# A change to a kernel

A Trainium2 kernel in Tile for eight cores. Each change is traced through the code before it is run; then its result is given, and at the end why.

## The inputs

From the reference program:

~~~python
D_MODEL = 1024
BATCH = 1
SEQ = 256
DEPTH = 1
GRID_W = 64
CTX_LEN = 256
DA_HEADS = 4
DA_QK_DIM = 64
DA_V_DIM = 2 * DA_QK_DIM
DA_WIDTH = DA_HEADS * DA_V_DIM
Q_BLOCK = 128
ROPE_THETA = 10000.0
ROPE_FREQS = DA_QK_DIM // 4
HY_WIDTH = D_MODEL // 2
HY_EMB_DIM = 33
HY_BANDS = (HY_EMB_DIM - 1) // 2
HY_FILTER_WIDTH = 64
HY_DECAY_TARGET = 1e-2
HY_FAST_DECAY = 0.3
HY_SLOW_DECAY = 1.5
N_EXPERTS = 32
TOP_K = 4
D_FF_EXPERT = D_MODEL
SWIGLU_LIMIT = 7.0
SWIGLU_ALPHA = 1.702
EXPERT_BLOCK = 256
EPS = 1e-6
Q_COLS = DA_HEADS * 2 * DA_QK_DIM
K_COLS = DA_HEADS * 2 * DA_QK_DIM
V_COLS = DA_WIDTH
HY_COLS = 3 * HY_WIDTH
GATE_COLS = 2 * D_MODEL
IN_COLS = Q_COLS + K_COLS + V_COLS + HY_COLS + GATE_COLS
IN_SPLITS = (Q_COLS, Q_COLS + K_COLS, Q_COLS + K_COLS + V_COLS, Q_COLS + K_COLS + V_COLS + HY_COLS)
kernel_name = "hybrid_diffattn_hyena_moe_dit_block"
~~~

The reference program's inputs, by name, type and shape, before any split over the cores:

~~~text
x: bfloat16 [1, 256, 1024]
c: bfloat16 [1, 1024]
ctx: bfloat16 [1, 256, 1024]
c_ctx: bfloat16 [1024]
ada_w: bfloat16 [1, 1024, 6144]
ada_b: bfloat16 [1, 6144]
norm1_g: bfloat16 [1, 1024]
norm2_g: bfloat16 [1, 1024]
w_in: bfloat16 [1, 1024, 5120]
b_in: bfloat16 [1, 5120]
q_norm_g: bfloat16 [1, 64]
k_norm_g: bfloat16 [1, 64]
lambda_q1: bfloat16 [1, 64]
lambda_k1: bfloat16 [1, 64]
lambda_q2: bfloat16 [1, 64]
lambda_k2: bfloat16 [1, 64]
subln_g: bfloat16 [1, 128]
conv_w: bfloat16 [1, 3, 1536]
conv_b: bfloat16 [1, 1536]
filt_w1: bfloat16 [1, 33, 64]
filt_b1: bfloat16 [1, 64]
filt_w2: bfloat16 [1, 64, 64]
filt_b2: bfloat16 [1, 64]
filt_w3: bfloat16 [1, 64, 64]
filt_b3: bfloat16 [1, 64]
filt_w4: bfloat16 [1, 64, 1024]
filt_freq: bfloat16 [1, 64]
hyena_bias: bfloat16 [1, 512]
w_up_a: bfloat16 [1, 512, 1024]
w_up_b: bfloat16 [1, 512, 1024]
w_out: bfloat16 [1, 1024, 1024]
router_w: bfloat16 [1, 1024, 32]
router_b: bfloat16 [1, 32]
exp_w1: bfloat16 [1, 32, 1024, 2048]
exp_b1: bfloat16 [1, 32, 2048]
exp_w2: bfloat16 [1, 32, 1024, 1024]
exp_b2: bfloat16 [1, 32, 1024]
~~~

## The kernel

This version passes the check below. Parts that the changes do not touch are left out, as marked.

~~~python
import math
from contextlib import ExitStack
import numpy as np
import concourse.bass as bass
import concourse.tile as tile
from concourse import mybir
F32 = mybir.dt.float32
BF = mybir.dt.bfloat16
ACT = mybir.ActivationFunctionType
OP = mybir.AluOpType
AX = mybir.AxisListType
RG = [list(range(8))]
C8 = ("core_a", "core_b", "hbm")
EPS = 1e-6
CAP = 64
DEPTH = 4
CHUNKS = [(0, 512), (512, 512)]
WBUFS = 5
WBUFS2 = 3
def input_shard_spec():
    return {
        "c": (None, C8),
        "c_ctx": (C8,),
        "ada_w": (None, C8, None),
        "w_up_a": (None, None, C8),
        "w_up_b": (None, None, C8),
        "w_out": (None, C8, None),
        "exp_w1": (None, C8, None, None),
        "exp_b1": (None, C8, None),
        "exp_w2": (None, C8, None, None),
        "exp_b2": (None, C8, None),
    }
def _bf(a):
    import ml_dtypes
    return np.ascontiguousarray(a, dtype=np.float32).astype(ml_dtypes.bfloat16)
def _const_rope():
    p = np.arange(128)
    freqs = 10000.0 ** (-np.arange(16) / 16.0)
    t = np.arange(256)
    pos = np.where(((p % 64) // 32 == 0)[:, None], (t // 64)[None, :], (t % 64)[None, :])
    ang = pos * freqs[p % 16][:, None]
    return np.concatenate([np.cos(ang), np.sin(ang)], 1).astype(np.float32)
def _const_bf():
    p = np.arange(128)
    upper = (p[:, None] < p[None, :]).astype(float)
    iota = np.tile(np.arange(CAP)[None, :], (128, 1))
    sel16 = (p[:, None] % 16 == np.arange(16)[None, :]).astype(float)
    s = np.arange(256)
    w = 2 * math.pi * (s[None, :] + 0.5) / 512.0
    ang = s[:, None] * w
    tabs = []
    for m in (np.cos(ang), np.sin(ang), np.cos(ang).T, np.sin(ang).T):
        tabs.append(m.reshape(2, 128, 256).transpose(1, 0, 2).reshape(128, 512))
    sel4 = np.zeros((128, 256))
    for e in range(4):
        sel4[e, e * 64 : (e + 1) * 64] = 1.0
    blk = (p[:, None] // 64 == p[None, :] // 64).astype(float)
    perm = np.zeros((128, 128))
    for m in range(128):
        if (m % 32) < 16:
            perm[m + 16, m] = -1.0
        else:
            perm[m - 16, m] = 1.0
    return _bf(np.concatenate([upper, iota, sel16, sel4, blk, perm] + tabs, 1))
def _const_filter():
    L = 256
    t = np.linspace(0.0, 1.0, L)[:, None]
    w = 2.0 * math.pi * np.arange(L)[:, None] / L
    f = np.linspace(1e-4, 15, 16)
    z = np.concatenate([t, np.cos(f * w), -np.sin(f * w)], axis=-1)
    zt = np.ascontiguousarray(z.T).astype(np.float32)
    deltas = np.abs(np.linspace(math.log(1e-2) / 1.5, math.log(1e-2) / 0.3, 512))
    decay = np.exp(-t * deltas).astype(np.float32)
    return zt, decay
def kernel(tc, ins, outs):
    nc = tc.nc
    V, S, G, T = nc.vector, nc.scalar, nc.gpsimd, nc.tensor
    out = outs[0]
    zt_np, decay_np = _const_filter()
    ident_d = nc.inline_tensor(_bf(np.eye(128)), name="constident")
    zt_d = nc.inline_tensor(zt_np, name="constzt")
    cf_d = nc.inline_tensor(_const_rope(), name="constrope")
    cb_d = nc.inline_tensor(_const_bf(), name="constb")
    decay_d = nc.inline_tensor(decay_np, name="constdecay")
    pid_v = nc.vector.partition_id()
    pid_g = nc.gpsimd.partition_id()
    pid_t = nc.tensor.partition_id()
    stack = ExitStack()
    persist = stack.enter_context(tc.sbuf_pool(name="persist", bufs=1))
    wp = stack.enter_context(tc.sbuf_pool(name="wp", bufs=WBUFS))
    psp = stack.enter_context(tc.psum_pool(name="ps", bufs=8))
    def ps(shape, dt=F32):
        return psp.tile(shape, dt, tag="ps", name="ps")
    def order(later, *earlier, cls=mybir.DependencyClass.NoSync):
        for e in earlier:
            tc.add_manual_dep(
                later.ins,
                e.ins.name,
                mybir.DependencyInfo(cls, mybir.DependencyReason.DATA),
                reason="engine order",
            )
        return later
    bulk = []
    def bulk_piece(o, i):
        d = nc.sync.dma_start(out=o, in_=i)
        if len(bulk) >= DEPTH:
            tc.add_manual_dep(
                d.ins,
                bulk[-DEPTH].ins.name,
                mybir.DependencyInfo(mybir.DependencyClass.Sync, mybir.DependencyReason.DATA),
                reason="bulk loads leave room for exchanges",
            )
        bulk.append(d)
    slots = [wp] * WBUFS
    w1t = {}
    w2t = {}
    def load_w1(e, hf):
        t = slots.pop(0).tile([128, 8, 1024], BF, tag="w", name=f"w1_{e}_{hf}")
        for k in range(8):
            bulk_piece(t[:, k, :], ins["exp_w1"][0, e, k * 128 : (k + 1) * 128, hf * 1024 : (hf + 1) * 1024])
        w1t[e, hf] = t
    def load_w2_pair():
        ts = [slots.pop(0).tile([128, 8, 1024], BF, tag="w", name=f"w2_{e}") for e in (2, 3)]
        for lo, w in CHUNKS:
            kk_ = 1024 // w
            for k in range(0, 8, kk_):
                for j in range(2):
                    src = ins["exp_w2"][0, 2 + j, k * 128 : (k + kk_) * 128, lo : lo + w]
                    bulk_piece(ts[j][:, k : k + kk_, lo : lo + w], src.rearrange("(k p) n -> p k n", p=128))
        w2t[2], w2t[3] = ts
    def load_w2(e):
        t = slots.pop(0).tile([128, 8, 1024], BF, tag="w", name=f"w2_{e}")
        for k in range(8):
            bulk_piece(t[:, k, :], ins["exp_w2"][0, e, k * 128 : (k + 1) * 128, :])
        w2t[e] = t
    loads = [lambda e=e, h=h: load_w1(e, h) for e in (0, 1) for h in (0, 1)]
    loads += [lambda: load_w2(0), lambda: load_w2(1)]
    loads += [lambda e=e, h=h: load_w1(e, h) for e in (2, 3) for h in (0, 1)]
    loads += [load_w2_pair]
    next_load = [0]
    def load_more():
        if next_load[0] < len(loads):
            loads[next_load[0]]()
            next_load[0] += 1
    identb = persist.tile([128, 128], BF, name="identb")[:]
    cb = persist.tile([128, 720], BF, name="cb")
    upper = cb[:, 0:128]
    iota = cb[:, 128:192]
    sel16 = cb[:, 192:208]
    sel4 = cb[:, 208:464]
    onesb = persist.tile([128, 128], BF, name="onesb")[:]
    onesf = persist.tile([128, 128], F32, name="onesf")
    identf = persist.tile([128, 128], F32, name="identf")
    epsc = persist.tile([128, 1], F32, name="epsc")
    negh = persist.tile([128, 1], F32, name="negh")
    A2 = persist.tile([128, 8], F32, name="A2")
    sh2 = persist.tile([128, 8], F32, name="sh2")
    g1h = persist.tile([128, 8], F32, name="g1h")
    g2h = persist.tile([128, 8], F32, name="g2h")
    wrA = persist.tile([128, 8, 32], F32, name="wrA")
    lb = persist.tile([32, 32], F32, name="lb")
    xw = persist.tile([128, 8, 32], F32, name="xw")
    xwb = persist.tile([128, 8, 2, 2, 16], BF, name="xwb")
    uTb = persist.tile([128, 8, 32], BF, name="uTb")
    sq2 = persist.tile([128, 8, 32], F32, name="sq2")
    hs = persist.tile([32, 1024], BF, name="hs")
    H = persist.tile([128, 2, 1024], BF, tag="H", name="H")
    Wg = persist.tile([128, 2, 4], F32, name="Wg")
    early_cm = tc.sbuf_pool(name="early", bufs=1)
    E = early_cm.__enter__()
    def tiny(o, i):
        nc.sync.dma_start(out=o, in_=i)
    vec = E.tile([128, 2, 128], BF, name="vec")
    V.memset(vec[:], 0.0)
    ccol = E.tile([128, 2], BF, name="ccol")
    adaw0 = E.tile([128, 2048], BF, tag="a0", name="adaw0")
    zt = E.tile([33, 256], F32, tag="u", name="zt")
    nc.scalar.dma_start(out=ccol[:, 0:1], in_=ins["c"].rearrange("o p -> p o"))
    nc.scalar.dma_start(out=ccol[:, 1:2], in_=ins["c_ctx"].rearrange("(p o) -> p o", o=1))
    for i in range(2):
        bulk_piece(adaw0[:, i * 1024 : (i + 1) * 1024], ins["ada_w"][0, :, i * 1024 : (i + 1) * 1024])
    nc.scalar.dma_start(out=identb, in_=ident_d[:, :])
    q = nc.gpsimd
    q.dma_start(out=vec[88:89, 0, 0:64], in_=ins["filt_b1"][:, :])
    q.dma_start(out=vec[89:90, 0, 0:64], in_=ins["filt_b2"][:, :])
    q.dma_start(out=vec[90:91, 0, 0:64], in_=ins["filt_b3"][:, :])
    q.dma_start(out=vec[91:92, 0, 0:64], in_=ins["filt_freq"][:, :])
    q.dma_start(out=vec[0:48, 0, :], in_=ins["ada_b"].rearrange("o (m p) -> (o m) p", p=128))
    q.dma_start(out=vec[48:56, 0, :], in_=ins["norm1_g"].rearrange("o (m p) -> (o m) p", p=128))
    X4 = E.tile([128, 4, 1024], BF, tag="X", name="X4")
    fw1b = E.tile([33, 64], BF, name="fw1b")
    fwb = E.tile([64, 2, 64], BF, name="fwb")
    for i in range(4):
        bulk_piece(X4[:, i, :], (ins["x"], ins["ctx"])[i // 2][0, (i % 2) * 128 : (i % 2 + 1) * 128, :])
        if i == 0:
            tiny(fw1b[:], ins["filt_w1"][0])
            tiny(zt[:], zt_d[:, :])
    pid_s = nc.sync.partition_id()
    WI = ins["w_in"]
    BI = ins["b_in"]
    hd_s = (pid_s // 2) * 128
    wqkv = E.tile([128, 3, 8, 128], BF, tag="wqkv", name="wqkv")
    fw4b = E.tile([64, 2, 64], BF, name="fw4b")
    cf = E.tile([128, 512], F32, name="cf")
    adaw1 = E.tile([128, 4096], BF, name="adaw1")
    decay = E.tile([128, 2, 64], F32, name="decay")
    why = E.tile([128, 3, 8, 64], BF, tag="why", name="why")
    cdft = E.tile([128, 4, 2, 256], BF, tag="cdft", name="cdft")
    tinies = [(fwb[:, 0, :], ins["filt_w2"][0]), (fwb[:, 1, :], ins["filt_w3"][0])]
    tinies.append((vec[62:65, 1, :], BI.rearrange("o (m p) -> (o m) p", p=512)[0:3, bass.ds(hd_s, 128)]))
    tinies.append((vec[61:62, 1, 0:64], ins["hyena_bias"][:, bass.ds(pid_s * 64, 64)]))
    tinies.append((vec[73:76, 1, 0:64], BI.rearrange("o (m p) -> (o m) p", p=512)[3:6, bass.ds(pid_s * 64, 64)]))
    tinies.append((vec[76:85, 1, 0:64], ins["conv_w"].rearrange("o t (s c) -> (o t s) c", c=512)[:, bass.ds(pid_s * 64, 64)]))
    tinies.append((vec[85:88, 1, 0:64], ins["conv_b"].rearrange("o (s c) -> (o s) c", c=512)[:, bass.ds(pid_s * 64, 64)]))
    tinies.append((vec[56:58, 1, :], BI.rearrange("o (m p) -> (o m) p", p=1024)[3:5, bass.ds(pid_s * 128, 128)]))
    tinies.append((fw4b[:], ins["filt_w4"][0].rearrange("k (s c) -> k s c", s=2)[:, :, bass.ds(pid_s * 64, 64)]))
    tinies.append((decay[:], decay_d[:, bass.ds(pid_s * 64, 64)].rearrange("(a p) c -> p a c", p=128)))
    def big(o, i):
        bulk_piece(o, i)
        if tinies:
            tiny(*tinies.pop(0))
    def ld_qkv(i):
        for h in range(2):
            big(
                wqkv[:, i, 4 * h : 4 * h + 4, :],
                WI[0, 512 * h : 512 * h + 512, bass.ds(hd_s + 512 * i, 128)].rearrange("(k p) n -> p k n", p=128),
            )
# ... lines 228 to 240 left out
    ET = mybir.EngineType
# ... lines 242 to 248 left out
    selv = E.tile([128, 128], BF, name="selv")
    V.memset(selv[:], 0.0)
    V.memset(selv[64:65, :], 1.0)
    rbz = E.tile([128, 32], BF, name="rbz")
    V.memset(rbz[:], 0.0)
    hzz = E.tile([64, 2, 3, 258], F32, name="hzz")
# ... lines 255 to 258 left out
    cfl = E.tile([128, 2], F32, name="cfl")
    cth = E.tile([128, 2], F32, name="cth")
    chl = E.tile([128, 2, 2], BF, name="chl")
# ... lines 262 to 269 left out
    adar = [
        E.tile([128, 8, 32], F32, name="adar0"),
        E.tile([128, 8, 64], F32, name="adar1"),
    ]
    adas = [E.tile([128, n, 2], F32, name=f"adas{n}") for n in adan]
    def ada_part(i):
        n = adan[i]
        adp = ps([128, n, 4])
        for m in range(n):
            T.matmul(adp[:, m, :], lhsT=adaw[i][:, m * 128 : (m + 1) * 128], rhs=chl[:].rearrange("p a b -> p (a b)"), start=True, stop=True)
        adah = E.tile([128, n, 2], F32, name=f"adah{n}")
        V.tensor_copy(adah[:], adp[:, :, 0:2])
        V.tensor_tensor(adas[i][:], adah[:], adp[:, :, 2:4], op=OP.add)
    def ada_exchange(i):
        with tc.collective(replica_groups=RG, shared_outs=[adar[i][:]], sems=1) as cc:
            (r0,) = cc.sems
            inc = cc.remote_dma_broadcast_einops(adar[i][:], adas[i][:].rearrange("p a b -> p (a b)"), remote_sem=r0, repeat="R p f -> S p R f")
            cc.wait_inc(r0, inc, acquire=[adar[i][:]])
# ... lines 288 to 296 left out
    fw1 = E.tile([33, 64], F32, name="fw1")
    fwf = E.tile([64, 2, 64], F32, name="fwf")
    fw4 = E.tile([64, 128], F32, name="fw4")
    frt = E.tile([64, 1], F32, name="frt")
    bfr = E.tile([64, 3], F32, name="bfr")
    hid = E.tile([64, 256], F32, tag="sqc", name="hid")
    arg = E.tile([64, 256], F32, tag="tmpx", name="arg")
    rnd = E.tile([64, 256], F32, tag="rawc", name="rnd")
    MAGIC = 12582912.0
    fps = [None] * 3
    def f_mm(l):
        fps[l] = ps([64, 256])
        if l == 0:
            T.matmul(fps[l][:], lhsT=fw1[:], rhs=zt[:], start=True, stop=True)
        else:
            T.matmul(fps[l][:], lhsT=fwf[:, l - 1, :], rhs=hid[:], start=True, stop=True)
    def f_id(l):
        S.activation(arg[:], fps[l][:], ACT.Identity, scale=frt[:], bias=bfr[:, l : l + 1])
    def f_red(l):
        V.tensor_scalar(rnd[:], arg[:], MAGIC, MAGIC, op0=OP.add, op1=OP.subtract)
        V.tensor_tensor(arg[:], arg[:], rnd[:], op=OP.subtract)
    def f_sin(l):
        S.activation(hid[:], arg[:], ACT.Sin, scale=6.28318)
    ss = E.tile([128, 4], F32, name="ss")
    rs = E.tile([128, 4], F32, name="rs")
    rB = E.tile([128, 512], F32, name="rB")
    junk = E.tile([128, 2, 1024], BF, tag="tw", bufs=3, name="junk")
    sqa = lambda i: S.activation(junk[:, 0], X4[:, i, :], ACT.Square, accum_out=ss[:, i : i + 1])
    xTb = E.tile([128, 8, 512], BF, name="xTb")
    tps = []
    def x_t(k):
        tp = ps([128, 512], BF)
        for i in range(4):
            T.transpose(tp[:, i * 128 : (i + 1) * 128], X4[:, i, k * 128 : (k + 1) * 128], identb)
        tps.append(tp)
    ev = lambda k, c: c(xTb[:, k, :], tps[k][:])
    vtA = E.tile([128, 128], F32, name="vtA")
    vps = ps([128, 128], BF)
    ad0 = E.tile([128, 16, 2], F32, name="ad0")
    A1 = E.tile([128, 8, 2], F32, name="A1")
    shl = E.tile([128, 8, 4], BF, name="shl")
    wq2 = E.tile([128, 2, 8, 128], BF, tag="a0", name="wq2")
    def product(i, g, eng):
        tw = E.tile([128, 8, 128], F32, tag="tw", bufs=3, name="tw")
        eng.tensor_tensor(tw[:], wqkv[:, i], A1[:, :, g : g + 1].broadcast_to([128, 8, 128]), op=OP.mult)
        return tw
# ... lines 343 to 373 left out
    wk2 = E.tile([128, 2, 2, 8, 128], BF, tag="X", name="wk2")
# ... lines 375 to 381 left out
    dr = E.tile([128, 4, 128], F32, tag="kn", name="dr")
# ... lines 383 to 400 left out
    def proj8(o, w, rhs_of, hl):
        for k in range(8):
            T.matmul(o, lhsT=w[:, k, :], rhs=rhs_of(k), start=(hl == 0 and k == 0), stop=(hl == 1 and k == 7))
# ... lines 404 to 416 left out
    vtB = E.tile([128, 128], F32, name="vtB")
# ... lines 418 to 424 left out
    wg = E.tile([128, 2, 8, 128], BF, name="wg")
# ... lines 426 to 431 left out
    wub = E.tile([64, 8, 128], BF, name="wub")
    bulk_piece(wub[:], ins["w_up_b"][0].rearrange("(r c) d -> c r d", c=64))
    wua = E.tile([128, 4, 128], BF, name="wua")
    bulk_piece(wua[:], ins["w_up_a"][0].rearrange("(h e) d -> e h d", e=128))
    wout = E.tile([128, 1024], BF, name="wout")
    bulk_piece(wout[:], ins["w_out"][0])
    wr = E.tile([128, 8, 32], BF, name="wr")
# ... lines 439 to 442 left out
    xm = [E.tile([128, 256], BF, name=f"xm{k}") for k in range(8)]
    def modulated(k):
        xn = E.tile([128, 256], F32, tag="xn", bufs=3, name="xn")
        G.tensor_tensor(xn[:], xTb[:, k, 0:256], rB[:, 0:256], op=OP.mult)
        S.activation(xm[k][:], xn[:], ACT.Identity, scale=A1[:, k, 0:1], bias=ad0[:, k, 0:1])
    for k in range(3):
        modulated(k)
    blkf = E.tile([128, 128], F32, name="blkf")
    V.tensor_copy(blkf[:], cb[:, 464:592])
    permf = E.tile([128, 128], F32, name="permf")
    V.tensor_copy(permf[:], cb[:, 592:720])
    shh = E.tile([128, 2, 2], F32, name="shh")
    shb = E.tile([128, 2, 2], F32, name="shb")
# ... lines 456 to 459 left out
    kn = E.tile([128, 512], F32, tag="kn", name="kn")
    qf = E.tile([128, 128], F32, name="qf")
# ... lines 462 to 465 left out
    class Norm:
        def __init__(self, src, rbs, n, bias, gcol, nm, dst, rope):
            self.src, self.rbs, self.n, self.bias, self.gcol, self.dst, self.rope = src, rbs, n, bias, gcol, dst, rope
            self.tmp = E.tile([128, n], F32, tag="tmp" + nm, name="tmp" + nm)
            self.raw = E.tile([128, n], F32, tag="raw" + nm, name="raw" + nm)
            self.sq = E.tile([128, n], F32, tag="sq" + nm, name="sq" + nm)
        def a(self):
            V.tensor_tensor(self.tmp[:], self.src[:], self.rbs, op=OP.mult)
            S.activation(self.sq[:], self.tmp[:], ACT.Square, bias=self.bias)
            V.tensor_scalar(self.raw[:], self.tmp[:], self.bias, vt[:, self.gcol : self.gcol + 1], op0=OP.add, op1=OP.mult)
        def b(self):
            self.sp = ps([128, self.n])
            T.matmul(self.sp[:], lhsT=blkf[:], rhs=self.sq[:], start=True, stop=True)
            if self.rope is not None:
                self.rp = ps([128, self.n])
                T.matmul(self.rp[:], lhsT=permf[:], rhs=self.raw[:], start=True, stop=True)
                G.tensor_tensor(self.tmp[:], self.raw[:], self.rope[0], op=OP.mult)
        def c(self):
            S.activation(self.sq[:], self.sp[:], ACT.Ln, bias=epsc[:], scale=1.0 / 64)
            S.activation(self.sq[:], self.sq[:], ACT.Exp, scale=-0.5)
        def d(self):
            if self.rope is not None:
                V.tensor_tensor(self.raw[:], self.rp[:], self.rope[1], op=OP.mult)
                V.tensor_tensor(self.raw[:], self.raw[:], self.tmp[:], op=OP.add)
            V.tensor_tensor(self.dst, self.raw[:], self.sq[:], op=OP.mult)
# ... lines 491 to 512 left out
    wv2 = E.tile([128, 8, 128], BF, name="wv2")
# ... lines 514 to 517 left out
    def h_mm(s_):
        hps[s_] = ps([64, 256])
        for k in range(8):
            T.matmul(hps[s_][:], lhsT=why[:, s_, k, :], rhs=xm[k][:], start=(k == 0), stop=(k == 7))
    def h_bias(s_):
        S.activation(hz[:, s_, 1:257], hps[s_][:], ACT.Identity, bias=vt[0:64, 73 + s_ : 74 + s_])
    cw = lambda s_, tap: vt[0:64, 76 + 3 * tap + s_ : 77 + 3 * tap + s_]
    cbias = lambda s_: vt[0:64, 85 + s_ : 86 + s_]
    def h_conv(s_):
        V.tensor_scalar(z[:, s_], hz[:, s_, 1:257], cw(s_, 1), cbias(s_), op0=OP.mult, op1=OP.add)
        V.scalar_tensor_tensor(z[:, s_], hz[:, s_, 0:256], cw(s_, 0), z[:, s_], op0=OP.mult, op1=OP.add)
        V.scalar_tensor_tensor(z[:, s_], hz[:, s_, 2:258], cw(s_, 2), z[:, s_], op0=OP.mult, op1=OP.add)
    def h_conv_pool(s_):
        zt_ = E.tile([64, 256], F32, tag="xn", bufs=3, name="zt_")
        G.tensor_scalar(z[:, s_], hz[:, s_, 1:257], cw(s_, 1), cbias(s_), op0=OP.mult, op1=OP.add)
        for tap in (0, 2):
            G.tensor_scalar(zt_[:], hz[:, s_, tap : tap + 256], cw(s_, tap), None, op0=OP.mult)
            G.tensor_tensor(z[:, s_], z[:, s_], zt_[:], op=OP.add)
# ... lines 536 to 539 left out
    pm = E.tile([128, 2, 512], F32, tag="tw", bufs=3, name="pm")
    sums = E.tile([128, 2], F32, name="sums")
    nmx = E.tile([128, 2], F32, name="nmx")
    sps = [None, None]
    def s_mm(m):
        sps[m] = ps([128, 512])
        T.matmul(sps[m][:], lhsT=qf[m * 64 : (m + 1) * 64, :], rhs=kn[m * 64 : (m + 1) * 64, :], start=True, stop=True)
    def s_max(m):
        V.reduce_max(nmx[:, m : m + 1], sps[m][:], axis=AX.X)
        V.tensor_scalar(nmx[:, m : m + 1], nmx[:, m : m + 1], -0.125, None, op0=OP.mult)
        S.activation(pm[:, m, :], sps[m][:], ACT.Exp, bias=nmx[:, m : m + 1], scale=0.125, accum_out=sums[:, m : m + 1])
    lt = E.tile([64, 2], F32, name="lt")
# ... lines 552 to 566 left out
    vsb = E.tile([128, 4, 128], BF, name="vsb")
    vcs = E.tile([128, 128], F32, name="vcs")
# ... lines 569 to 583 left out
    le = E.tile([128, 2], F32, name="le")
    S.activation(le[:], lps[:], ACT.Exp)
    lam = E.tile([128, 1], F32, name="lam")
    u = E.tile([64, 256], F32, tag="u", name="u")
    ub = E.tile([64, 256], BF, name="ub")
# ... lines 589 to 595 left out
    pc = E.tile([128, 512], BF, tag="tmpx", name="pc")
# ... lines 597 to 600 left out
    ksd = E.tile([128, 2, 2, 64], BF, name="ksd")
    kk = E.tile([128, 2, 2, 64], F32, tag="tmpc", name="kk")
# ... lines 603 to 610 left out
    uT = E.tile([128, 2, 64], BF, name="uT")
# ... lines 612 to 615 left out
    pT = E.tile([128, 4, 128], BF, tag="rawx", name="pT")
# ... lines 617 to 627 left out
    kf = E.tile([128, 2, 2, 64], F32, tag="sqx", name="kf")
    S.mul(kf[:], kfp[:], 1.0 / 256)
    T12 = E.tile([128, 2, 2, 2, 64], F32, tag="tw", bufs=3, name="T12")
    V.tensor_tensor(T12[:, 0], up[:], kf[:, :, 0, :].unsqueeze(2).broadcast_to([128, 2, 2, 64]), op=OP.mult)
    V.tensor_tensor(T12[:, 1], up[:], kf[:, :, 1, :].unsqueeze(2).broadcast_to([128, 2, 2, 64]), op=OP.mult)
    Y = E.tile([128, 2, 2, 64], BF, name="Y")
# ... lines 634 to 638 left out
    so = E.tile([128, 1], F32, name="so")
    jo = E.tile([128, 128], F32, tag="sqq", name="jo")
    S.activation(jo[:], op_[:], ACT.Square, accum_out=so[:])
    ro = E.tile([128, 1], F32, name="ro")
# ... lines 643 to 651 left out
    on = E.tile([128, 128], BF, name="on")
# ... lines 653 to 655 left out
    oaT = E.tile([128, 128], BF, name="oaT")
    V.tensor_scalar(oaT[:], otp[:], vt[:, 58:59], 0.8, op0=OP.mult, op1=OP.mult)
    V.scalar_tensor_tensor(u[:], u[:], vt[0:64, 61:62], yp[:], op0=OP.mult, op1=OP.add)
    obT = E.tile([64, 256], BF, name="obT")
    V.tensor_tensor(obT[:], u[:], z[:, 0], op=OP.mult)
    oag = E.tile([128, 8, 128], BF, tag="kn", name="oag")
    obg = E.tile([64, 8, 256], BF, tag="wqkv", name="obg")
# ... lines 663 to 668 left out
    hb = E.tile([128, 2], F32, name="hb")
    V.tensor_scalar(hb[:], vt[:, 56:58], 0.5, None, op0=OP.mult)
    th = E.tile([128, 2, 256], F32, tag="tw", bufs=3, name="th")
# ... lines 672 to 677 left out
    ad1 = E.tile([128, 32], F32, name="ad1")
# ... lines 679 to 685 left out
    wrf = E.tile([128, 8, 32], F32, tag="rawc", name="wrf")
    V.tensor_copy(wrf[:], wr[:])
    sh2b = E.tile([128, 8, 32], F32, tag="sqc", name="sh2b")
    V.tensor_copy(sh2b[:], sh2[:].unsqueeze(2).broadcast_to([128, 8, 32]))
    xown = E.tile([128, 8, 32], BF, name="xown")
# ... lines 691 to 697 left out
    mab = E.tile([128, 2, 256], F32, tag="T12", name="mab")
    V.scalar_tensor_tensor(mab[:, 0], th[:, 0, :], 1.0, uap[:], op0=OP.add, op1=OP.mult)
    V.scalar_tensor_tensor(mab[:, 1], th[:, 1, :], 1.0, ubp[:], op0=OP.add, op1=OP.mult)
    mg = E.tile([128, 256], BF, name="mg")
    V.tensor_tensor(mg[:], mab[:, 0], mab[:, 1], op=OP.add)
    pt_s = [E.tile([128, 4, 256], BF, name="pt_s0", tag="why"), E.tile([128, 4, 256], BF, name="pt_s1", tag="cdft")]
    pr_all = E.tile([128, 2, 8, 4, 32], BF, tag="X", name="pr")
# ... lines 705 to 732 left out
    L = late
# ... lines 734 to 737 left out
    b1 = L.tile([128, 4, 128], BF, name="b1")
    b2 = L.tile([128, 4, 128], BF, name="b2")
# ... lines 740 to 744 left out
    sqs = persist.tile([128, 32], F32, name="sqs")
# ... lines 746 to 754 left out
    r2 = persist.tile([32, 1], F32, name="r2")
# ... lines 756 to 759 left out
    lg = persist.tile([32, 32], F32, name="lg")
    V.scalar_tensor_tensor(lg[:], lgp[:], r2[:], lb[:], op0=OP.mult, op1=OP.add)
    m8 = persist.tile([32, 8], F32, name="m8")
    V.max(m8[:], lg[:])
    nm = persist.tile([32, 1], F32, name="nm")
    V.tensor_scalar(nm[:], m8[:, 0:1], -1.0, None, op0=OP.mult)
    ex = persist.tile([32, 32], F32, name="ex")
    S.activation(ex[:], lg[:], ACT.Exp, bias=nm[:])
    S.preload_act_table_set("exp_and_others")
    sw = persist.tile([32, 1], F32, name="sw")
    wts = persist.tile([32, 32], F32, name="wts")
# ... lines 771 to 783 left out
    xrow = L.tile([128, 2, 1024], BF, name="xrow")
# ... lines 785 to 793 left out
    b1c = L.tile([128, 4, 16], F32, name="b1c")
# ... lines 795 to 798 left out
    pof = L.tile([128, 2, 1024], BF, name="pof")
    mkb = L.tile([128, 2, 4], BF, name="mkb")
    rk = L.tile([128, 2, 4], F32, name="rk")
    oh = L.tile([128, 2, 4, CAP], BF, name="oh")
    ohw = L.tile([128, 2, 4, CAP], BF, name="ohw")
    xg = L.tile([128, 8, 256], BF, tag="xg", name="xg")
# ... lines 805 to 818 left out
                k = 2 * kh + j
                for a in range(2):
                    T.matmul(gp[:, j, :], lhsT=H[:, a, k * 128 : (k + 1) * 128], rhs=oh[:, a, es].rearrange("p e s -> p (e s)"), start=(a == 0), stop=(a == 1))
            V.tensor_tensor(
                xg[:, 2 * kh : 2 * kh + 2, p_ * 128 : (p_ + 1) * 128],
                gp[:],
                sh2[:, 2 * kh : 2 * kh + 2].unsqueeze(2).broadcast_to([128, 2, 128]),
                op=OP.add,
            )
    gather(0)
    G.memset(pof[:], 0.0)
    while next_load[0] < len(loads):
        load_more()
    acts = []
    def dense(w, rhs, bias, t0, nt, ks, o=None, c0=None):
        c0 = t0 * 128 if c0 is None else c0
        if o is None:
            o = ps([128, nt, CAP])
            T.matmul(o[:], lhsT=bias, rhs=identb[:, t0 : t0 + nt].unsqueeze(2).broadcast_to([128, nt, CAP]), start=True, stop=False)
        for k in ks:
            for t in range(nt):
                T.matmul(o[:, t, :], lhsT=w[:, k, c0 + t * 128 : c0 + (t + 1) * 128], rhs=rhs(k), start=False, stop=(k == 7 and t == nt - 1))
        return o
    def up_proj(e, between=None):
        halves = []
        gt = L.tile([128, 512], F32, tag="gt", name="gt")
        ut = L.tile([128, 512], F32, tag="ut", name="ut")
        sg = L.tile([128, 512], F32, tag="sg", name="sg")
        at = L.tile([128, 8, CAP], BF, tag="at", bufs=4, name="at")
        for hf, o in enumerate((gt, ut)):
            gps = ps([128, 8, CAP])
            for f in range(8):
                for k in range(8):
                    T.matmul(gps[:, f, :], lhsT=w1t[e, hf][:, k, f * 128 : (f + 1) * 128], rhs=xg[:, k, e * CAP : (e + 1) * CAP], start=(k == 0), stop=(k == 7))
            bc = b1c[:, e, hf * 8 : hf * 8 + 8].unsqueeze(2).broadcast_to([128, 8, CAP])
            V.tensor_tensor(o[:].rearrange("p (f s) -> p f s", f=8), gps[:], bc, op=OP.add)
            if hf == 0:
                V.tensor_scalar(gt[:], gt[:], 7.0, None, op0=OP.min)
                S.activation(sg[:], gt[:], ACT.Tanh, scale=0.5 * 1.702)
                if between is not None:
                    between()
                V.scalar_tensor_tensor(sg[:], sg[:], 1.0, gt[:], op0=OP.add, op1=OP.mult)
        V.tensor_scalar(ut[:], ut[:], 7.0, -7.0, op0=OP.min, op1=OP.max)
        V.scalar_tensor_tensor(at[:].rearrange("p f s -> p (f s)"), ut[:], 1.0, sg[:], op0=OP.add, op1=OP.mult)
        acts.append(at)
    def scaled(o, yT, j, t0, nt):
        V.tensor_tensor(yT[:, t0 : t0 + nt, j, :], o[:], g2h[:, t0 : t0 + nt].unsqueeze(2).broadcast_to([128, nt, CAP]), op=OP.mult)
    def rows(yT, y, t0, nt):
        for h, cp in enumerate((S.copy, V.tensor_copy)):
            n2 = nt // 2
            tp = ps([128, n2 * 128], BF)
            for t in range(n2):
                T.transpose(tp[:, t * 128 : (t + 1) * 128], yT[:, t0 + h * n2 + t].rearrange("p j s -> p (j s)"), identb)
            cp(y[:, (t0 + h * n2) * 128 : (t0 + (h + 1) * n2) * 128], tp[:])
    yT = [L.tile([128, 8, 2, CAP], BF, name=f"yT{i}") for i in range(2)]
    ysb = [L.tile([128, 1024], BF, name=f"y{i}") for i in range(2)]
    st = L.tile([128, 2, 256], BF, name="st")
    up_proj(0)
    front_cm.__exit__(None, None, None)
    gather(1)
    V.tensor_tensor(b2[:], b2[:], b2[:], op=OP.add)
    for a in range(2):
        V.tensor_tensor(ohw[:, a], oh[:, a], Wg[:, a, :].unsqueeze(2).broadcast_to([128, 4, CAP]), op=OP.mult)
    cps = ps([1, 4])
    for a in range(2):
        T.matmul(cps[:], lhsT=onesb[:, 0:1], rhs=mkb[:, a, :], start=(a == 0), stop=(a == 1))
    cmx = L.tile([1, 1], F32, name="cmx")
    cmi = L.tile([1, 1], mybir.dt.int32, name="cmi")
    V.reduce_max(cmx[:], cps[:], axis=AX.X)
    V.tensor_copy(cmi[:], cmx[:])
    up_proj(1)
    for j in range(2):
        scaled(dense(w2t[j], lambda k: acts[j][:, k, :], b2[:, j, :], 0, 8, range(8)), yT[0], j, 0, 8)
    REST = 256 - CAP
    parts = [(0, 128), (128, REST - 128)]
    most = nc.values_load(cmi[0:1, 0:1], min_val=0, max_val=256)
    with tc.If(most > CAP):
        ohf = L.tile([128, 2, REST], BF, name="ohf")
        owf = L.tile([128, 2, REST], BF, name="owf")
        rkb = L.tile([128, 2], F32, name="rkb")
        stf = L.tile([128, 2, 256], BF, name="stf")
        xgf = L.tile([128, 8, REST], BF, name="xgf")
        atf = L.tile([128, 8, REST], BF, name="atf")
        yf = L.tile([128, 2, 1024], BF, name="yf")
        def dense_rest(wt, bias, col, rhs):
            o = ps([128, REST])
            T.matmul(o[:], lhsT=bias, rhs=col.broadcast_to([128, REST]), start=True, stop=False)
            for k in range(8):
                T.matmul(o[:], lhsT=wt[:, k, :], rhs=rhs[:, k, :], start=False, stop=(k == 7))
            return o
        with tc.For_i(0, 4) as e:
            ee = bass.ds(e, 1)
            for b in range(REST // CAP):
                V.tensor_scalar(rkb[:], rk[:, :, ee].rearrange("p a e -> p (a e)"), -float(CAP * (b + 1)), None, op0=OP.add)
                V.tensor_tensor(
                    ohf[:, :, b * CAP : (b + 1) * CAP],
                    iota.unsqueeze(1).broadcast_to([128, 2, CAP]),
                    rkb[:].unsqueeze(2).broadcast_to([128, 2, CAP]),
                    op=OP.is_equal,
                )
            V.tensor_tensor(owf[:], ohf[:], Wg[:, :, ee].broadcast_to([128, 2, REST]), op=OP.mult)
            for c, (c0, cw_) in enumerate(parts):
                tp = ps([128, 256], BF)
                for a in range(2):
                    T.transpose(tp[0:cw_, a * 128 : (a + 1) * 128], owf[:, a, c0 : c0 + cw_], identb)
                V.tensor_copy(stf[0:cw_, c, :], tp[0:cw_, :])
            with tc.For_i(0, 8) as k:
                gp = ps([128, REST])
                for a in range(2):
                    T.matmul(gp[:], lhsT=H[:, a, bass.ds(k * 128, 128)], rhs=ohf[:, a, :], start=(a == 0), stop=(a == 1))
                V.tensor_scalar(xgf[:, bass.ds(k, 1), :].rearrange("p a s -> p (a s)"), gp[:], sh2[:, bass.ds(k, 1)], None, op0=OP.add)
            with tc.For_i(0, 8) as f:
                wt2 = [L.tile([128, 8, 128], BF, name=f"wt{i}") for i in range(2)]
                for i in range(2):
                    src = ins["exp_w1"][0, ee, :, bass.ds(f * 128 + i * 1024, 128)]
                    nc.gpsimd.dma_start(out=wt2[i][:], in_=src.rearrange("e (k p) n -> p (e k) n", p=128))
                bias = b1[:, ee, :].rearrange("p e n -> p (e n)")
                og = dense_rest(wt2[0], bias, identb[:, bass.ds(f, 1)], xgf)
                ou = dense_rest(wt2[1], bias, identb[:, bass.ds(f + 8, 1)], xgf)
                gt = L.tile([128, 512], F32, tag="gt", name="gt")[:, 0:REST]
                ut = L.tile([128, 512], F32, tag="ut", name="ut")[:, 0:REST]
                sg = L.tile([128, 512], F32, tag="sg", name="sg")[:, 0:REST]
                V.tensor_scalar(gt, og[:], 7.0, None, op0=OP.min)
                S.activation(sg, gt, ACT.Tanh, scale=0.5 * 1.702)
                V.scalar_tensor_tensor(sg, sg, 1.0, gt, op0=OP.add, op1=OP.mult)
                V.tensor_scalar(ut, ou[:], 7.0, -7.0, op0=OP.min, op1=OP.max)
                V.scalar_tensor_tensor(atf[:, bass.ds(f, 1), :].rearrange("p a s -> p (a s)"), ut, 1.0, sg, op0=OP.add, op1=OP.mult)
            with tc.For_i(0, 8) as t:
                wt = L.tile([128, 8, 128], BF, name="wt0")
                src = ins["exp_w2"][0, ee, :, bass.ds(t * 128, 128)]
                nc.gpsimd.dma_start(out=wt[:], in_=src.rearrange("e (k p) n -> p (e k) n", p=128))
                o = dense_rest(wt, b2[:, ee, :].rearrange("p e n -> p (e n)"), identb[:, bass.ds(t, 1)], atf)
                yTf = L.tile([128, REST], BF, name="yTf")
                V.tensor_scalar(yTf[:], o[:], g2h[:, bass.ds(t, 1)], None, op0=OP.mult)
                for c, (c0, cw_) in enumerate(parts):
                    tp = ps([128, 128], BF)
                    T.transpose(tp[0:cw_, :], yTf[:, c0 : c0 + cw_], identb)
                    V.tensor_copy(yf[0:cw_, c, bass.ds(t * 128, 128)], tp[0:cw_, :])
            for a in range(2):
                for n in range(2):
                    o = ps([128, 512])
                    for c, (c0, cw_) in enumerate(parts):
                        T.matmul(o[:], lhsT=stf[0:cw_, c, a * 128 : (a + 1) * 128], rhs=yf[0:cw_, c, n * 512 : (n + 1) * 512], start=(c == 0), stop=(c == 1))
                    V.tensor_tensor(pof[:, a, n * 512 : (n + 1) * 512], pof[:, a, n * 512 : (n + 1) * 512], o[:], op=OP.add)
    tail_cm = tc.manual_schedule(engines={ET.PE, ET.DVE, ET.Activation, ET.Pool})
    tail_cm.__enter__()
    def pair0():
        rows(yT[0], ysb[0], 0, 8)
        stp = ps([128, 2, 256], BF)
        for pr_ in range(2):
            for a in range(2):
                T.transpose(stp[:, pr_, a * 128 : (a + 1) * 128], ohw[:, a, 2 * pr_ : 2 * pr_ + 2, :].rearrange("p e s -> p (e s)"), identb)
        V.tensor_copy(st[:], stp[:])
    up_proj(2, pair0)
    up_proj(3)
    ov = out[0].rearrange("(r a j) d -> a r j d", r=8, a=2)
    state = [{} for _ in CHUNKS]
    def pieces(c):
        lo, w = CHUNKS[c]
        kb = 1024 // w
        os_ = state[c]["os"] = [None, None]
        for k in range(0, 8, kb):
            for j in range(2):
                os_[j] = dense(w2t[2 + j], lambda k: acts[2 + j][:, k, :], b2[:, 2 + j, :], lo // 128, w // 128, range(k, k + kb), o=os_[j])
            yield
    def base(c):
        lo, w = CHUNKS[c]
        cs = slice(lo, lo + w)
        ops = state[c]["ops"] = []
        for a in range(2):
            op2 = ps([128, w])
            T.matmul(op2[:], lhsT=st[:, 0, a * 128 : (a + 1) * 128], rhs=ysb[0][:, cs], start=True, stop=False)
            T.matmul(op2[:], lhsT=identb, rhs=pof[:, a, cs], start=False, stop=False)
            ops.append(op2)
    def base2(c):
        lo, w = CHUNKS[c]
        state[c]["fp"] = [ps([16, w]) for _ in range(2)]
        for a in range(2):
            T.matmul(state[c]["fp"][a][:], lhsT=sel16, rhs=xrow[:, a, lo : lo + w], start=True, stop=False)
    def scale(c):
        lo, w = CHUNKS[c]
        for j in range(2):
            scaled(state[c]["os"][j], yT[1], j, lo // 128, w // 128)
    def combine(c):
        lo, w = CHUNKS[c]
        cs = slice(lo, lo + w)
        po = L.tile([128, 2, w], BF, tag="po", bufs=2, name="po")
        for a in range(2):
            op2 = state[c]["ops"][a]
            T.matmul(op2[:], lhsT=st[:, 1, a * 128 : (a + 1) * 128], rhs=ysb[1][:, cs], start=False, stop=True)
            (S.copy if a == 0 else V.tensor_copy)(po[:, a, :], op2[:])
        fr = state[c]["fr"] = L.tile([128, 2, w], BF, tag=("gt", "sg", "fr2")[c], name="fr")
        with tc.collective(replica_groups=RG, shared_outs=[fr[:]], sems=1) as cc:
            (r0,) = cc.sems
            inc = cc.remote_dma_broadcast_einops(fr[:], po[:], remote_sem=r0, rearrange="R (S j) a d -> S (R j) a d")
            cc.wait_inc(r0, inc, acquire=[fr[:]])
    def final(c):
        lo, w = CHUNKS[c]
        cs = slice(lo, lo + w)
        fr = state[c]["fr"]
        fo = L.tile([16, 2, w], BF, tag="fo", bufs=2, name="fo")
        for a in range(2):
            fp = state[c]["fp"][a]
            T.matmul(fp[:], lhsT=sel16, rhs=fr[:, a, :], start=False, stop=True)
            (S.copy if a == 0 else V.tensor_copy)(fo[:, a, :], fp[:])
        fc = L.tile([128, 2, w], BF, tag=("ut", "xg", "fc2")[c], name="fc")
        with tc.collective(replica_groups=RG, shared_outs=[fc[:]], sems=1) as cc:
            (r0,) = cc.sems
            inc = cc.remote_dma_broadcast_einops(fc[:], fo[:], remote_sem=r0, repeat="R j a d -> S (R j) a d")
            cc.wait_inc(r0, inc, acquire=[fc[:]])
        nc.sync.dma_start(out=ov[0][:, :, cs], in_=fc[:, 0, :])
        (nc.scalar if c == n_ch - 1 else nc.sync).dma_start(out=ov[1][:, :, cs], in_=fc[:, 1, :])
    n_ch = len(CHUNKS)
    base(0)
    for _ in pieces(0):
        pass
    scale(0)
    for c in range(n_ch):
        lo, w = CHUNKS[c]
        todo = pieces(c + 1) if c + 1 < n_ch else iter(())
        next(todo, None)
        base2(c)
        rows(yT[1], ysb[1], lo // 128, w // 128)
        if c + 1 < n_ch:
            base(c + 1)
        next(todo, None)
        combine(c)
        for _ in todo:
            pass
        if c + 1 < n_ch:
            scale(c + 1)
        if c > 0:
            final(c - 1)
    final(n_ch - 1)
    tail_cm.__exit__(None, None, None)
    stack.close()
~~~

## The check

Each version is built for the chip and then run in the instruction-level simulator with its race detector on. The run must end, and the outputs must be finite and agree with the reference within bounds. A version can fail by a data race, a semaphore race, a deadlock, NaN or inf, wrong values, a read of memory that it has not written, or a refusal by the build. The simulator fills memory that was never written with NaN and refuses most reads of bytes that still belong to an earlier tile. Tile gives a tile its slot at its first write; tiles of one tag take their slots in the order in which the code first writes them, while other ready work may be reordered; a deadlock over slots is found when the kernel is built.

## Change 1, to the kernel above

~~~diff
--- before.py
+++ after.py
@@ -14,7 +14,7 @@
 EPS = 1e-6
 CAP = 64
 DEPTH = 4
-CHUNKS = [(0, 512), (512, 512)]
+CHUNKS = [(0, 512), (512, 256), (768, 256)]
 WBUFS = 5
 WBUFS2 = 3
 def input_shard_spec():
@@ -1016,6 +1016,8 @@
         lo, w = CHUNKS[c]
         cs = slice(lo, lo + w)
         fr = state[c]["fr"]
+        if "fp" not in state[c]:
+            base2(c)
         fo = L.tile([16, 2, w], BF, tag="fo", bufs=2, name="fo")
         for a in range(2):
             fp = state[c]["fp"][a]
@@ -1037,7 +1039,8 @@
         lo, w = CHUNKS[c]
         todo = pieces(c + 1) if c + 1 < n_ch else iter(())
         next(todo, None)
-        base2(c)
+        if c == n_ch - 1:
+            base2(c)
         rows(yT[1], ysb[1], lo // 128, w // 128)
         if c + 1 < n_ch:
             base(c + 1)
~~~

### Trace

1. The hunks.
 - Hunk 1: `CHUNKS` becomes (0,512), (512,256), (768,256). It reaches `load_w2_pair`, `pieces`, `base`, `base2`, `combine`, `final`, tags `fr2` and `fc2`, and the number of collectives.
 - Hunk 2: `final` calls `base2(c)` when `state[c]` has no `fp`; this touches two PSUM tiles, `sel16` and `xrow`.
 - Hunk 3: the loop calls `base2` only for c=2.

2. Is `w2` fully loaded? For w=512, `kk_`=2: four k steps, two experts, 8 DMAs. For w=256, `kk_`=4: two steps, two experts, 4 DMAs each, 8 for the two chunks. The total of 16 equals the old one. Columns 0–511, 512–767 and 768–1023 cover 1024. Source and destination are both [128, 4, 256]. Complete.

3. Does `pieces` cover all k? Chunk 0 has `kb`=2 and four yields. Chunks 1 and 2 have `kb`=4 and two yields, k 0–3 and 4–7. In trip c=0 the first `next` runs k 0–3 of chunk 1, the second k 4–7, and `for _ in todo` only finishes the generator, so `scale(1)` follows both. Chunk 2 has `t0`=6, `nt`=2, `c0`=768; its bias rhs is `identb[:, 6:8]` broadcast to [128,2,64]. `os` holds 128 fp32, 512 bytes, inside a bank. The bias matmul alone has `start=True`. The Trainium skill's PSUM page says such a start clears the bits of that bank's written quadrants only; each accumulating tile has its own bank.

4. `rows` with `nt`=2 gives `n2`=1: h=0 writes columns `t0*128` to +128, h=1 the next 128. For chunk 1, t0=4: 512–639 and 640–767. For chunk 2, 768–895 and 896–1023. `combine(c)` reads exactly `cs` of `ysb[1]`, all written.

5. Can the eight PSUM slots jam?
 - Before the loop: `ops0` 2 and `os0` 2; `scale(0)` frees `os0`.
 - c=0: `ops0` 2, `os1` 2, transposes 2, `ops1` 2: 8 at most. `combine(0)` frees `ops0`, `scale(1)` frees `os1`.
 - c=1: `ops1` 2, `os2` 2, transposes 2, `ops2` 2: 8. Then `combine(1)` and `scale(2)` free four, the transpose copies two more, and `final(0)` takes `fp0` 2.
 - c=2: `ops2` 2, `fp2` 2, transposes 2; `combine(2)` frees `ops2`; `final(1)` takes `fp1` 2.
 Every release needed is written earlier on ScalarE or VectorE than the request, so the manual order holds no cycle.

6. Does each `fp` get its opening matmul? c=0 and c=1 enter `final` without the key, so `base2` starts each bank with `xrow`, then `fr` accumulates. c=2 gets it in the loop and `final(2)` skips it. Each bank gets one start and one stop. `xrow` is untagged and stays live; `sel16` lies in `persist`. `base2` is defined in the same scope.

7. Do the tags collide? `fr` uses gt, sg, fr2; `fc` uses ut, xg, fc2. After `up_proj(3)` gt, sg, ut and xg have no later reader: `acts` holds its results in `at`. Their slots are 2048, 2048, 2048 and 4096 bytes; `fr0` and `fc0` need 2048, the others 1024. `po` and `fo` have two buffers, and the third tile waits for the first exchange, which `final(0)` or its successor already consumes.

8. Could exchanges cross? The order is fr0, fr1, fc0, fr2, fc1, fc2 on every core, each in its own `tc.collective` with its own `r0`, wait and acquire. fc0 precedes fr2 in the code, and nothing in fr2 is needed by fc0. The einops strings do not name w. No circular wait appears.

9. Space: `fr2` and `fc2` add 2048 bytes. Printed `persist` is about 14580, five `wp` slots 81920, and three more of `WBUFS2`, taken as coexisting, 49152: 145652. Printed late tiles: through `xg` 16688, gt/ut/sg 6144, `at` 4096, `yT` 4096, `y` 4096, `st` 1024, overflow branch about 17300, `po` 4096, `fo` 4096: about 61630. The sum is 207284; with the growth 209332, against about 208 KiB. About 3.5 KB remains for padding and unseen tiles. The late pool's opening is left out, so this is the thinnest margin, yet the printed sum fits.

10. Output: `ov[..][:, :, cs]` takes three disjoint column ranges covering 0–1023, each from a [128, w] `fc`; c=2 sends its second half by `nc.scalar`.

11. No fault was found. The riskiest new access is `fp` opened late inside `final`, closed by `if "fp" not in state[c]: base2(c)` ahead of the `fr` matmul. The remaining risk is space for the two new tags. A pass is expected.

Verdict before the run: it passes the check (chance of passing: 85 in 100).

### Result

The version passed the check.

## Why change 1 passed

A near version deadlocked:

~~~text
concourse.bass_interp.DeadlockException: Deadlock detected!
Tile ps_2249 (needed by I-2250, InstMatmult from kernel.py::871) is waiting for a slot of tag 'ps' (without tag= or offset=, a tile's tag is its name) of pool 'ps' (bufs=8); all of that tag's slots are held by ps_2179, ps_2180, ps_2191, ps_2194, ps_2225, ps_2235, ps_2245, ps_2246.
If the tiles on a line above must be live at the same time, raise bufs= for their tag or give some of them another tag.
Core 0, ins I-2251, InstTensorCopy from kernel.py::872 deadlocked waiting for instruction I-2250, InstMatmult from kernel.py::871 to complete in instruction I-2251
[cut]
~~~

From that version to this one:

~~~diff
--- before.py
+++ after.py
@@ -1017,4 +1017,6 @@
         cs = slice(lo, lo + w)
         fr = state[c]["fr"]
+        if "fp" not in state[c]:
+            base2(c)
         fo = L.tile([16, 2, w], BF, tag="fo", bufs=2, name="fo")
         for a in range(2):
@@ -1038,5 +1040,6 @@
         todo = pieces(c + 1) if c + 1 < n_ch else iter(())
         next(todo, None)
-        base2(c)
+        if c == n_ch - 1:
+            base2(c)
         rows(yT[1], ysb[1], lo // 128, w // 128)
         if c + 1 < n_ch:
~~~

The risk is the PSUM pool: tag `ps` has `bufs=8`, and `fp` tiles live from `base2` until the copies in `final`. By the code, a request in the manually ordered tail must not need a release that depends on work written after it on its own engine.

The near version called `base2(c)` in every trip. In trip c=1 it held fp0, ops1, os2 and fp1, two each, which is 8. `rows` then asked for a ninth tile, yet all eight are released by code written later: ops1 in `combine(1)`, os2 in `scale(2)`, fp0 in `final(0)` and fp1 in `final(1)`.

The message fits. The gaps in its numbers make ps_2179/2180 likely fp0, ps_2191/2194 ops1, ps_2225/2235 os2 (ten apart: one tile, a bias matmul, eight matmuls) and ps_2245/2246 fp1. ps_2249 would be the first transpose tile, and I-2251 its copy.

Now `if c == n_ch - 1:` keeps the `base2` call ahead of `rows` out of trips 0 and 1. Trip 1 peaks at ops1, os2, two transposes and ops2: 8. fp0 opens in `final(0)`, after `combine(1)` and `scale(2)` have freed four. In trip 2 no `os` is left, so even fp0, ops2, fp2 and two transposes make 8.

With two chunks the old placement fitted: in its last trip fp0, ops1, fp1 and two transposes also made 8.

On a chip. No chip run of this version is shown, and a pass in the simulator leaves that open.

The trace in hindsight. Step 5 decided it: it gives trip 1 as 8 without any `fp` tile, and places fp0 after the releases. Its trip 2 line leaves out fp0, which may still be held; with it the count is 8, so the conclusion stands. Step 6 closes the late opening of each `fp`.

In step 9 "The sum is 207284" does not follow from the rounded figures beside it: 145652 + 61630 is 207282, and 209330 with 2048 of growth. Unrounded, and with `cmx` and `cmi`, the printed late tiles come to 61632, which does give 207284. This leaves the conclusion alone. That step also rested on left-out lines for the late pool and on taking `WBUFS2` slots as coexisting; the result settles that the space fits, not the exact margin. The result also settles the doubts over the tags and the collective order, in the simulator.

To carry over. When a pipelined loop gains a chunk, recount the PSUM slots in a middle trip, including accumulators opened early and freed only in a later call. In a manual order, check that no release a request needs depends on work written after it on its engine.
